# A change to a kernel

A Trainium2 kernel in raw Bass. Each change is traced through the code before it is run; then its result is given, and at the end why.

## The inputs

From the reference program:

~~~python
D_MODEL = 1024
BATCH = 1
SEQ = 512
DEPTH = 2
CHUNK = 64
Q_BLOCK = 128
EPS = 1e-6
GLA_HEADS = 4
GLA_DK = 64
GLA_DV = 128
GLA_RANK = 16
GLA_TAU = 16.0
DSA_HEADS = 4
DSA_HD = 128
IDX_HEADS = 8
IDX_HD = 64
TOPK_MAX = 256
DIFF_HEADS = 4
DIFF_HD = 64
BR_W = 512
N_BRANCH = 3
SIZES = [
    GLA_HEADS * GLA_DK, GLA_HEADS * GLA_DK, GLA_HEADS * GLA_DV, GLA_RANK, BR_W,
    DSA_HEADS * DSA_HD, DSA_HEADS * DSA_HD, DSA_HEADS * DSA_HD,
    IDX_HEADS * IDX_HD, IDX_HD, IDX_HEADS, BR_W,
    DIFF_HEADS * 2 * DIFF_HD, DIFF_HEADS * 2 * DIFF_HD, DIFF_HEADS * 2 * DIFF_HD, BR_W,
    N_BRANCH * D_MODEL,
]
N_IN = int(sum(SIZES))
SPLIT_AT = [int(s) for s in np.cumsum(SIZES)[:-1]]
F32 = jnp.float32
MIX_WIDTH = D_MODEL
POOL_WIDTH = D_MODEL // 2
POOL_WINDOWS = (2, 4, 8, 16)
POOL_GROUPS = len(POOL_WINDOWS)
POOL_GC = POOL_WIDTH // POOL_GROUPS
HEAD_DIM = 64
NSA_HEADS = (MIX_WIDTH - POOL_WIDTH) // HEAD_DIM
KV_GROUPS = 2
CMP_LEN = 32
CMP_STRIDE = 16
def setup_inputs(seed=0):
    out = dict(first_inputs(seed))
    for name, value in second_inputs(seed + 1).items():
        if name != "x":
            out[name + "_2"] = value
    return out
def setup_inputs(seed=0):
    import zlib
    import numpy as np
    out = dict(_drawn_inputs(seed))
    spreads = {}
    factors = {'gla_norm_g': 5.658,
     'dsa_qn_g': 8.0,
     'dsa_kn_g': 8.0,
     'diff_qn_g': 6.488,
     'diff_kn_g': 6.386,
     'diff_lq1': 3.253,
     'diff_lk1': 4.669,
     'b_mod_2': 3.077,
     'norm1_2': 7.665,
     'q_norm_2': 8.0,
     'k_norm_2': 8.0}
    for name, (base, spread) in spreads.items():
        noise = np.random.default_rng([zlib.crc32(name.encode()), seed]).standard_normal(out[name].shape)
        drawn = base * np.exp(spread * noise) if base else spread * noise
        out[name] = __import__('jax').numpy.asarray(drawn.astype(out[name].dtype))
    for name, factor in factors.items():
        out[name] = (out[name] * factor).astype(out[name].dtype)
    return out
~~~

## The kernel

This version passes the check below. Parts that the changes do not touch are left out, as marked.

~~~python
import numpy as np
from contextlib import ExitStack
import concourse.bass as bass
from concourse import mybir
ALU = mybir.AluOpType
ACT = mybir.ActivationFunctionType
F32 = mybir.dt.float32
F32R = mybir.dt.float32r
BF16 = mybir.dt.bfloat16
I32 = mybir.dt.int32
AX = mybir.AxisListType.X
P = 128
DEPTH = 2
T = 512
TILES = T // P
D = 1024
KC = D // P
CHUNK = 64
EPS = 1e-6
NEG = -(2.0 ** 100)
TAKEN = -3.0e38
UNSEEN = -1.0e38
C_GQ, C_GK, C_GV, C_GA, C_GZ = 0, 256, 512, 1024, 1040
C_BQ, C_BK, C_BV, C_IQ, C_IK, C_IW, C_BZ = 1552, 2064, 2576, 3088, 3600, 3664, 3672
C_CQ, C_CK, C_CV, C_CZ, C_GATE = 4184, 4696, 5208, 5720, 6232
GLA_RANK, GLA_DK, GLA_TAU, IDX_HEADS, TOPK = 16, 64, 16.0, 8, 128
E_U, E_Q, E_K, E_V = 0, 512, 1024, 1408
N_V = 408
N_CMP, CMP_LEN, CMP_STRIDE = 31, 32, 16
FF_GROUPS = 8
RING, SPLIT = 6, 5
MODS = 2
WIDTH = [P * (t + 1) for t in range(TILES)]
AT = [sum(WIDTH[:t]) for t in range(TILES)]
MANY = [2, 2, 1, 1]
QUADS = [(t, j, p) for t in range(TILES) for j in range(2) for p in range(0, 4, MANY[t])]
SCRATCH = 4
MOD_STEPS = 48
MOD_FIRST = 61
COLS = {}
def _cols():
    n = 0
    for l in range(DEPTH):
        for name, k in (("norm_g", 8), ("dsa_q", 1), ("dsa_k", 1), ("diff_q", 1), ("diff_k", 1),
                        ("norm1", 8), ("norm2", 8), ("pool_scale", 4)):
            COLS[name, l] = n
            n += k
    return n
N_COLS = _cols()
def unit(name, l, block, col, n, slices, rows=D, w="w_in", row0=0, act="h"):
    quarters, chunks = (1, KC) if name == "small" else (rows // 256, 2)
    return dict(name=name, l=l, block=block, col=col, n=n, slices=slices, quarters=quarters, chunks=chunks,
                w=w, row0=row0, act=act)
def tok(n=512, c0=0):
    return [("tok", t, c0, n) for t in range(TILES)]
def feat(blocks=4, c0=0):
    return [("feat", b, c0 + b * P, P) for b in range(blocks)]
def halves():
    return [(f"feat{half}", b, b * P, P) for half in range(2) for b in range(4)]
FIRST = """
# ... lines 61 to 114 left out
SECOND = """
# ... lines 116 to 145 left out
def steps(order, l, named):
    out = []
    for word in order.split():
        kind, *rest = word.rstrip("/").split(".")
        rest = [int(x) if x.isdigit() else x for x in rest]
        if kind in named:
            out.append(("front" if word.endswith("/") else "sweep", named[kind], *rest))
        elif kind == "evac":
            out.append((kind, named[rest[0]], *rest[1:]))
        else:
            out.append((kind, l, *rest))
    return out
def make_timeline(blocks=(1, 2), layers=DEPTH):
    line, units = [], []
    named = {}
    def sweeps(u):
        units.append(u)
        i = len(units) - 1
        named[u["name"]] = i
        return [("sweep", i, p, q) for p in range(len(u["slices"]) // 2) for q in range(u["quarters"])]
    def norm_head(stage, first, then=[]):
        two = lambda kind, pair: [(kind, stage, 2 * pair), (kind, stage, 2 * pair + 1)]
        stats = lambda pair: two("stats", pair) + [("scale", stage, pair)]
        last = line[-4:]
        if last and all(x[0] == "sweep" for x in last):
            del line[-4:]
            line.extend(stats(0) + last[0:3] + two("turn", 0) + last[3:4] + stats(1))
            line.extend(first[0:3] + two("turn", 1) + first[3:4] + then + first[4:])
        else:
            line.extend(stats(0) + [("columns",)] + two("stats", 1) + two("turn", 0) + [("scale", stage, 1)])
            line.extend(first[0:2] + two("turn", 1) + first[2:4] + [("constants",)] + then + first[4:])
    if 1 in blocks:
        for l in range(layers):
            U = lambda name, col, n, slices, **k: sweeps(unit(name, l, 1, col, n, slices, **k))
# ... lines 180 to 189 left out
            def branch(b):
                for c in range(2):
                    U(f"gate{b}{c}", C_GATE + b * D + c * 512, 512, tok())
                    U(f"br{b}{c}", c * 512, 512, tok(), rows=512, w=f"w_br{b}", act="y")
# ... lines 194 to 203 left out
    if 2 in blocks:
        for l in range(layers):
            U = lambda name, col, n, slices, **k: sweeps(unit(name, l, 2, col, n, slices, **k))
# ... lines 207 to 229 left out
        for n, step in enumerate(line):
# ... lines 231 to 236 left out
        after = {}
# ... lines 238 to 243 left out
        for n, step in enumerate([None] + old):
# ... lines 245 to 248 left out
    for step in line:
# ... lines 250 to 260 left out
MOVED = {"act": """prob_turn.b.0.0>logit_exp.b.0.2 cq.1.1>prob_turn.b.1.1 decay3.2>decay3.3 mix0.0.2>mix0.0.1
# ... lines 262 to 268 left out
def orders(line, units):
    own = {"pe": line}
    for engine, moved in MOVED.items():
        own[engine] = seq = list(line)
        for l in sorted({u["l"] for u in units}):
            named = {u["name"]: i for i, u in enumerate(units) if u["l"] == l}
            for pair in moved.split():
                step, place = (steps(word, l, named)[0] for word in pair.split(">"))
                seq.remove(step)
                seq.insert(seq.index(place) + 1, step)
    return own
class Ledger:
    def __init__(self, known=None):
        self.count, self.events, self.known = {}, {}, known
        self.sems, self.banks, self.last = {}, {}, {}
    def mark(self, sem, *keys, by=1):
        self.sems[sem.name] = sem
        self.count[sem.name] = self.count.get(sem.name, 0) + by
        for key in keys:
            self.note(key, sem)
        return by
    def note(self, key, sem):
        assert key not in self.events, key
        self.events[key] = (sem.name, self.count[sem.name])
    def now(self, sem):
        return self.count[sem.name]
    def at(self, *key):
        if self.known is None:
            return 1
        return self.known.events[key if len(key) > 1 else key[0]][1]
    def place(self, *key):
        if self.known is None:
            return self.any, 1
        name, value = self.known.events[key if len(key) > 1 else key[0]]
        return self.by_name[name], value
ROOTS = 7
BANK_RINGS = {"proj": ((0,), (1,), (2,), (3,)), "aux": ((4,), (5,), (6,)), "out": ((7,),),
              "logit": ((0, 1), (2, 3)), "logit0": ((2, 3),), "low": ((0,), (1,)), "pair": ((4, 5),), "aux6": ((6,),),
              "logit_b": ((4,), (5,)), "logit_c": ((4, 5),), "turn": ((4,), (5,), (6,), (7,))}
def build(nc, a, out, known=None, blocks=(1, 2), layers=DEPTH):
# ... lines 309 to 315 left out
    G = len(stream)
    last_use, unread, first = {}, {}, 0
    for k, step in enumerate(line):
        if step[0] == "sweep":
            last_use[start[step[1]] + step[3]] = k
    for k, step in enumerate(line):
# ... lines 322 to 325 left out
    L = Ledger(known)
    bank_of = known.banks if known else L.banks
    scr_slot, scr_prev, n, holder = {}, {}, 0, {}
    for step in line:
# ... lines 330 to 340 left out
        elif step[0] in ("k_rot", "q_rot", "cmp_key"):
# ... lines 342 to 349 left out
    def y_free(step):
        _, l, m, t = step
        if m == "c":
            return [("turned", ("key_turn", l, "ck", TILES - 1))]
        prev = scr_prev["scr", step]
        return [] if prev is None else [("free", prev)]
    def y_at(l, m, t):
        return ybuf[:, t] if m == "c" else scr[:, scr_slot["scr", ("y_tok", l, m, t)]]
    with ExitStack() as ctx:
        def sb(name, shape, dt=F32):
            return ctx.enter_context(nc.sbuf_tensor(name, shape, dt))
        def semaphore(name):
            return ctx.enter_context(nc.semaphore(name))
        product, act_high, act_result = semaphore("product"), semaphore("act_high"), semaphore("act_result")
        dve_result, pool_low = semaphore("dve_result"), semaphore("pool_low")
        const_loaded, x_loaded, old_x_loaded = semaphore("const_loaded"), semaphore("x_loaded"), semaphore("old_x_loaded")
        first_x_loaded = semaphore("first_x_loaded")
        late_loaded = semaphore("late_loaded")
        vec_loaded, cmp_loaded, rates_loaded = semaphore("vec_loaded"), semaphore("cmp_loaded"), semaphore("rates_loaded")
        mod_loaded, raw_loaded = [semaphore(f"mod_loaded{i}") for i in range(MODS)], [semaphore(f"raw_loaded{i}") for i in range(RING)]
        cmp_w_loaded = semaphore("cmp_w_loaded")
        x_saved, stored = semaphore("x_saved"), semaphore("stored")
        L.any = product
        L.by_name = {sem.name: sem for sem in (product, act_high, act_result, dve_result, pool_low, x_loaded, first_x_loaded, *raw_loaded)}
        mark, note, at, place, now = L.mark, L.note, L.at, L.place, L.now
        xm = sb("xm", [P, TILES, D])
        hTh, hTl = sb("hTh", [P, KC, T], F32R), sb("hTl", [P, KC, T], F32R)
        with nc.sbuf_tensor("yarena", [P, 16 * 256], F32) as yarena:
            pass
        yTh, yTl = sb("yTh", [P, 4, T], F32R), sb("yTl", [P, 4, T], F32R)
        with nc.sbuf_tensor("raw", [P, RING, 2, 512], F32) as raw:
# ... lines 381 to 391 left out
        with nc.sbuf_tensor("arena", [P, 64 * 256], F32) as arena:
# ... lines 393 to 397 left out
        with nc.sbuf_tensor("bands", [P, 640], F32) as bands:
# ... lines 399 to 404 left out
        stat = sb("stat", [P, 8, 32])
        nsm = sb("nsm", [P, 4, 32])
# ... lines 407 to 410 left out
        ps = ctx.enter_context(nc.psum_tensor("ps", [P, 8, 512], F32))
# ... lines 412 to 416 left out
        def region(kb, *shape, of=None):
            n = int(np.prod(shape))
            v = (arena if of is None else of)[:, kb * 256:kb * 256 + n]
            names = "abcd"[:len(shape)]
            if len(shape) > 1:
                v = v.rearrange(f"p ({' '.join(names)}) -> p {' '.join(names)}",
                                **{m: s for m, s in zip(names[1:], shape[1:])})
            return v
# ... lines 425 to 428 left out
        PR = {"b": region(48, 2, 1, 512), "c": region(16, 2, 2, 512)}
        PT = {"b": region(40, 4, 512), "c": region(24, 4, 512)}
# ... lines 431 to 441 left out
        S = region(40, 2, 8, 128)
# ... lines 443 to 446 left out
        kT4, cT, cd, ktk = region(0, 4, T), region(8, 4, T), region(16, 4, 512), region(24, 4, 384)
        rot, qtk, qT8 = region(30, 4, 128), region(32, 4, 512), region(40, 4, T)
        cw, cX = region(0, 2, 16, 64, of=yarena), region(8, 2, 16, 2, 31, of=yarena)
        w2s = region(61, 2, 64)[0:64]
        utk, vt = region(48, 4, 512), region(56, 4, 256)
        V4, cS, PTc = region(60, 2, 64), region(62, 256), tokr[:, :, :].rearrange("p g (n q) -> p g n q", n=4)
        grow, poolw = region(8, D), region(12, 4, P)
        small4 = region(14, 512)
        silk, silv, kcT = small4[:, 0:64], small4[:, 64:320], small4[:, 320:384]
        PP, PP0 = region(32, 2, 2, 512), region(24, 2, 2, 256)
        PPT = [region(0, 4, 2, 4, P, of=yarena), region(16, 4, 2, 4, P)]
        ffacc, grow2 = region(0, TILES, D, of=arena2), region(16, D, of=arena2)
        hgain = glag[:, :, :].rearrange("p l (j n) -> p (l j) n", j=2)
        F = [(yTh, yTl), (f2h, f2l)]
        SS = {"ek": 4, "eq": 5, "bq": 0, "bk": 1, "cq": 2, "ck": 3}
        def q_scale(m, t, h):
            n = parts[m] * (4 * t + h)
            return stat[:, SS[m + "q"], n:n + parts[m]]
        def ppt_free(l, t, j):
            return ("value2", l, t - 1, j) if t else ("turned", ("cmp_turn", l, TILES - 1)) if j else ("hidden", l, 1)
        def prob_of(t, n):
            return (PP if t else PP0)[:, n % 2]
        def ppt_copy(t, j, p, b0):
            if MANY[t] == 2:
                return (PPT[j][:, 0:t + 1, p // 2].rearrange("p c h q -> p c (h q)"), ps[:, b0:b0 + t + 1])
            dst = PPT[j][:, 0:t + 1, p // 2, 2 * (p % 2):2 * (p % 2) + 2].rearrange("p c o q -> p o c q")
            return dst, ps[:, b0:b0 + 2, 0:WIDTH[t]].rearrange("p o (c q) -> p o c q", q=P)
        def piece(buffer, slot, u):
            v = buffer[:, slot].rearrange("p c n -> p (c n)")
            return v.rearrange("p (c n) -> p c n", c=u["chunks"])[:, :, 0:u["n"]]
        def col(name, l, k=0, n=1):
            c = COLS[name, l] + k
            return colT[:, c:c + n]
        def y_parts(step):
            _, l, m, t = step
            y = y_at(l, m, t)
            if m != "a":
                return [(y, ps[:, bank_of.get(("value", l, m, t), 0)], z_[m][:, t])]
            heads = lambda v, odd: v.rearrange("p (n o d) -> p n o d", n=2, o=2)[:, :, odd]
            return [(heads(y, odd), ps[:, bank_of.get((("gla_out", l, t), odd), 0), 0:256].rearrange("p (n d) -> p n d", n=2),
                     heads(z_[m][:, t], odd)) for odd in range(2)]
# ... lines 488 to 494 left out
        def _(sp):
# ... lines 496 to 525 left out
            def load_mod(m):
                l, k = m // MOD_STEPS, m % MOD_STEPS
                if m == 1:
                    sp.wait_ge(dve_result, at("c_act"))
                if m >= MODS:
                    sp.wait_ge(dve_result, at("mod", m - MODS))
                sp.dma_start(modw[:, m % MODS], a["w_mod_2"][l, P * k:P * k + P, :])\
                    .then_inc(mod_loaded[m % MODS], mark(mod_loaded[m % MODS], ("modw", m), by=16))
# ... lines 534 to 536 left out
            for step in line:
# ... lines 538 to 566 left out
                elif step[0] == "layer":
# ... lines 568 to 571 left out
                    elif 1 in blocks:
                        sp.wait_ge(product, at("merged_turned", layers - 1, 0))
                    vl = lambda dst, src: sp.dma_start(dst, src).then_inc(vec_loaded, mark(vec_loaded, by=16))
                    vl(rot, a["rot"].rearrange("(t p) n -> p t n", p=P))
                    if l == 0:
# ... lines 577 to 629 left out
        def _(pe):
            turn = {}
            def bank(ring, key):
                n = turn.get(ring, 0)
                turn[ring] = n + 1
                b = BANK_RINGS[ring][n % len(BANK_RINGS[ring])]
                for x in b:
                    if x in L.last:
                        pe.wait_ge(*place("free", L.last[x]))
                    L.last[x] = key
                L.banks[key] = b[0]
                return ps[:, b[0]:b[0] + 2] if len(b) == 2 else ps[:, b[0]]
            def turn4(dst, src, n=4):
                for c in range(n):
                    last = pe.transpose(dst[:, c * P:(c + 1) * P], src[:, c * P:(c + 1) * P], ident)
                return last
# ... lines 646 to 703 left out
            for step in own["pe"]:
# ... lines 705 to 799 left out
                elif kind == "logits":
                    _, l, m, t, h = step
                    W = WIDTH[t]
# ... lines 803 to 842 left out
                elif kind == "q_rope":
                    _, l, t = step
                    b = bank("aux", step)
                    pe.wait_ge(dve_result, at("roped_q", l, t))
                    turn4(b, tokr[:, t % 2]).then_inc(product, mark(product, ("turned", step)))
                elif kind == "cmp_turn":
# ... lines 849 to 885 left out
                elif kind == "pool_band":
                    _, l, g = step
                    b = bank("aux6", step)
                    pe.wait_ge(vec_loaded, at("rope_loaded", l))
                    for t in range(TILES):
                        pe.wait_ge(act_result, at("utk", l, t))
# ... lines 892 to 928 left out
                elif kind == "pair_logits":
                    _, l, t, j, p = step
                    W = WIDTH[t]
# ... lines 932 to 965 left out
                        last = pe.transpose(b[:, 0, g * P:(g + 1) * P], cS[:, g * P:(g + 1) * P], ident)
                    last.then_inc(product, mark(product, ("turned", step)))
                elif kind == "pair_value":
                    _, l, t, j = step
                    if j == 0:
                        if t == 0:
                            pe.wait_ge(dve_result, at("rooted", l, "eq", 1))
                            pe.wait_ge(dve_result, at("rooted", l, "cmp"))
                        bank("out", ("o", l, t))
                    b = ps[:, L.banks["o", l, t]]
                    if j == 0:
                        pe.wait_ge(act_result, at("PTc", l, t))
                        pe.wait_ge(act_result, at("V4", l))
# ... lines 979 to 998 left out
        def _(act):
            def high(g):
                u = stream[g][0]
                act.wait_ge(*place("raw", g))
                if g >= SPLIT:
                    act.wait_ge(product, at("used", g - SPLIT))
                act.activation(piece(wh, g % SPLIT, u), piece(raw, g % RING, u), ACT.Copy)\
                    .then_inc(act_high, mark(act_high, ("high", g)))
            made, seen_sweep = [0], [next(x for x in line if x[0] == "sweep")]
            def scratch(key):
                if scr_prev[key] is not None:
                    act.wait_ge(*place("free", scr_prev[key]))
                return scr[:, scr_slot[key]]
# ... lines 1012 to 1088 left out
            for step in own["act"]:
# ... lines 1090 to 1106 left out
                elif kind == "stats":
# ... lines 1108 to 1114 left out
                    squared = scr[:, 2 * (t % 2):2 * (t % 2) + 2].rearrange("p a n -> p (a n)") if opening else xn[:, t % 2]
                    act.activation(squared, xm[:, t], ACT.Square, accum_out=stat[:, 7, t:t + 1])\
                        .then_inc(act_result, mark(act_result, ("ss", stage, t)))
                    if opening and t % 2 == 1:
# ... lines 1119 to 1123 left out
                elif kind == "scale":
                    _, stage, pair = step
                    act.wait_ge(dve_result, at("root", step))
                    act.activation(xn[:, 0], xm[:, 2 * pair], ACT.Copy, scale=nsm[:, 3, 0:1])\
                        .then_inc(act_result, mark(act_result, ("xn", stage, 2 * pair)))
                elif kind == "turn":
                    _, stage, t = step
                    for hb in range(2 * (t % 2)):
                        for t2 in (t - 1, t):
                            st = ("turn", stage, t2)
                            act.wait_ge(dve_result, at("h32", st, hb))
                            act.activation(hTh[:, 4 * hb:4 * hb + 4, t2 * P:(t2 + 1) * P],
                                           ps[:, bank_of.get((st, hb), 0)].rearrange("p (c n) -> p c n", c=4), ACT.Copy)\
                                .then_inc(act_result, mark(act_result, ("hh", st, hb)))
                elif kind in ("q_turn", "key_turn"):
                    _, l, m, t = step
                    m = m[0]
                    r = "q" if kind == "q_turn" else "k"
                    dst = (qT if r == "q" else kT)[m][:, :, t * P:(t + 1) * P]
                    name = {"b": "dsa_", "c": "diff_"}[m] + r
                    act.wait_ge(product, at("turned", step))
# ... lines 1145 to 1275 left out
                elif kind == "pair_exp":
# ... lines 1277 to 1284 left out
                    elif n in (4, 5):
                        act.wait_ge(dve_result, at("roped_q", l, TILES - 1))
                    else:
                        act.wait_ge(product, at("prob_turned", l, n - 2))
# ... lines 1289 to 1324 left out
        def _(dve):
            def rsqrt(y, v, room=None, *keys):
                m, n = v.shape[0], v.shape[-1]
                half, tmp, root = nsm[0:m, 2, 0:n], nsm[0:m, 3, 0:n], y if room is None else room[:, 0:n]
                dve.tensor_scalar(root.bitcast(I32), v.bitcast(I32), -0.5, float(0x5f3759df), ALU.mult, ALU.add)\
                    .then_inc(dve_result, mark(dve_result))
                dve.wait_ge(dve_result, now(dve_result))
                dve.tensor_scalar(half, v, -0.5, None, ALU.mult).then_inc(dve_result, mark(dve_result))
                dve.wait_ge(dve_result, now(dve_result))
                for r in range(3):
                    dve.tensor_tensor(tmp, root, half, ALU.mult).then_inc(dve_result, mark(dve_result))
                    dve.wait_ge(dve_result, now(dve_result))
                    dve.tensor_tensor(tmp, tmp, root, ALU.mult).then_inc(dve_result, mark(dve_result))
                    dve.wait_ge(dve_result, now(dve_result))
                    dve.scalar_tensor_tensor(y if r == 2 else root, tmp, 1.5, root, ALU.add, ALU.mult)\
                        .then_inc(dve_result, mark(dve_result, *(keys if r == 2 else ())))
                    dve.wait_ge(dve_result, now(dve_result))
            def evacuate(i, s):
# ... lines 1343 to 1349 left out
                    if s == 0:
                        dve.memset(gaT[64:96, :], 1.0).then_inc(dve_result, mark(dve_result, ("ones_row", l)))
                    dve.wait_ge(act_result, at("small", l, s))
                    dve.tensor_copy(ikT[64:128, 256 * s:256 * s + 256], b[0:64, 0:256])\
                        .then_inc(dve_result, mark(dve_result, ("keys", l, s), free))
                elif name in ("ek", "eq"):
                    nh, c = (4, 0) if name == "ek" else (8, 16)
                    dve.wait_ge(act_result, at("sq", i, s))
                    dve.wait_ge(dve_result, at("h", ("a", l), TILES - 1, 1))
                    dve.tensor_reduce(ps[:, ROOTS, c + idx * nh:c + (idx + 1) * nh],
                                      scr[:, scr_slot[key], 0:64 * nh].rearrange("p (h d) -> p h d", h=nh), AX, ALU.add)\
                        .then_inc(dve_result, mark(dve_result, ("sumsq", l, name, idx), ("free", key)))
                elif name == "ev":
                    dve.wait_ge(act_result, at("gates_tanh", l, idx))
                    dve.tensor_scalar(gts[:, idx], gts[:, idx], 1.0, 0.5, ALU.add, ALU.mult)\
                        .then_inc(dve_result, mark(dve_result, ("gates", l, idx)))
# ... lines 1366 to 1379 left out
                elif name[:2] == "fu":
                    g = int(name[2])
                    t0, n = (0, T) if mode == "feat" else (256 * int(mode[4]), 256)
                    tmp, b = scr[:, scr_slot[key], 0:n], b[:, 0:n]
                    dve.wait_ge(product, at("product", i, s))
                    if scr_prev[key] is not None:
                        dve.wait_ge(*place("free", scr_prev[key]))
                    dve.tensor_scalar(tmp, b, 0.0, None, ALU.max).then_inc(dve_result, mark(dve_result))
                    dve.wait_ge(dve_result, now(dve_result))
                    dve.tensor_tensor(b, b, tmp, ALU.mult).then_inc(dve_result, mark(dve_result, ("relu2", i, s), ("free", key)))
                    dve.wait_ge(dve_result, now(dve_result))
                    dve.wait_ge(act_result, at("fh", i, s))
# ... lines 1392 to 1447 left out
                    dst = xm[:, idx, c * 512:(c + 1) * 512]
                    dve.wait_ge(product, at("product", i, s))
                    dve.wait_ge(old_x_loaded, at("old_x", l, idx))
                    stage = ("n", l + 1) if l + 1 < layers else ("a", 0) if 2 in blocks else "end"
                    fin = [("x", stage, idx)] if c == 1 else []
                    dve.tensor_tensor(dst, b, dst, ALU.add).then_inc(dve_result, mark(dve_result, free, *fin))
            def rotate(x, tmp, table, nh, rows=P):
                for half in range(2):
                    sine = table[:, 64 + 32 * half:96 + 32 * half].unsqueeze(1).to_broadcast([rows, nh, 32])
                    dve.tensor_tensor(tmp[:, :, 32 * half:32 * half + 32], x[:, :, 32 - 32 * half:64 - 32 * half],
                                      sine, ALU.mult).then_inc(dve_result, mark(dve_result))
                    dve.wait_ge(dve_result, now(dve_result))
                dve.tensor_tensor(x, x, table[:, 0:64].unsqueeze(1).to_broadcast([rows, nh, 64]), ALU.mult)\
                    .then_inc(dve_result, mark(dve_result))
                dve.wait_ge(dve_result, now(dve_result))
            for step in own["dve"]:
# ... lines 1464 to 1536 left out
                elif kind == "turn":
# ... lines 1538 to 1540 left out
                    for hb in range(2):
                        pair = []
                        for t2 in (t - 1, t):
# ... lines 1544 to 1547 left out
                            if stage[0] == "n":
                                g = col("norm_g", stage[1], 4 * hb, 4).unsqueeze(2).to_broadcast([P, 4, P])
                                dve.tensor_tensor(v, v, g, ALU.mult).then_inc(dve_result, mark(dve_result, ("h32", st, hb)))
                            else:
                                lo = (0 if stage[0] == "a" else 24) + 4 * hb
                                g = gain[:, 0 if stage[0] == "a" else 1, 4 * hb:4 * hb + 4].unsqueeze(2).to_broadcast([P, 4, P])
                                shift = modT[:, stage[1], lo:lo + 4].unsqueeze(2).to_broadcast([P, 4, P])
                                dve.tensor_tensor(v, v, g, ALU.mult).then_inc(dve_result, mark(dve_result))
                                dve.wait_ge(dve_result, now(dve_result))
# ... lines 1557 to 1563 left out
                elif kind == "rstd":
                    l, name = step[1:3]
                    nh = 4 if name[0] == "b" else 8
                    s = stat[:, SS[name], 0:4 * nh]
                    v = nsm[:, 0, 0:4 * nh]
                    if name[0] == "e":
                        nh, half = {"ek": 8, "eq": 16}[name], step[3]
                        s, c = stat[:, SS[name], nh * half:nh * half + nh], {"ek": 0, "eq": 16}[name] + nh * half
                        v = ps[:, ROOTS, c:c + nh]
                        dve.wait_ge(dve_result, at("sumsq", l, name, 2 * half + 1))
                        dve.tensor_scalar(v, v, 1.0 / 64, EPS, ALU.mult, ALU.add).then_inc(dve_result, mark(dve_result))
                        dve.wait_ge(dve_result, now(dve_result))
                        rsqrt(s, v, ps[:, ROOTS, 64:112], ("rooted", l, name, half))
                        continue
                    dve.wait_ge(dve_result, at("sumsq", l, name, TILES - 1))
                    dve.tensor_scalar(v, s, nh / 512.0, EPS, ALU.mult, ALU.add).then_inc(dve_result, mark(dve_result))
                    dve.wait_ge(dve_result, now(dve_result))
                    if name[1] == "q":
                        rsqrt(nsm[:, 1, 0:4 * nh], v)
                        dve.tensor_scalar(s, nsm[:, 1, 0:4 * nh], float(nh / 512.0) ** 0.5, None, ALU.mult)\
                            .then_inc(dve_result, mark(dve_result, ("rstd", l, name)))
                        dve.wait_ge(dve_result, now(dve_result))
                    else:
                        rsqrt(s, v)
                elif kind == "key_turn":
                    _, l, name, t = step
                    nh = 4 if name[0] == "b" else 8
                    dve.wait_ge(act_result, at("ktok", l, name[0], t))
                    kv = ktok[:, t].rearrange("p (h d) -> p h d", h=nh)
                    r = stat[:, SS[name], t * nh:(t + 1) * nh].unsqueeze(2).to_broadcast([P, nh, 512 // nh])
                    dve.tensor_tensor(kv, kv, r, ALU.mult).then_inc(dve_result, mark(dve_result, ("scaled_key", l, name, t)))
                elif kind == "index":
                    _, l, t, h = step
                    key = step
                    W = WIDTH[t]
# ... lines 1599 to 1750 left out
                elif kind == "gains":
# ... lines 1752 to 1754 left out
                    dve.wait_ge(dve_result, now(dve_result))
                    for j, (name, lo) in enumerate((("norm1", 8), ("norm2", 32))):
                        dve.scalar_tensor_tensor(gain[:, j], modT[:, l, lo:lo + 8], 1.0, col(name, l, 0, 8),
                                                 ALU.add, ALU.mult).then_inc(dve_result, mark(dve_result))
                        dve.wait_ge(dve_result, now(dve_result))
                elif kind in ("k_rot", "q_rot"):
                    _, l, t = step
                    key = ("scr", step)
                    name, nh = ("ek", 4) if kind == "k_rot" else ("eq", 8)
                    x = (ktk if name == "ek" else qtk)[:, t, 0:64 * nh]
                    x3 = x.rearrange("p (h d) -> p h d", h=nh)
                    dve.wait_ge(*place(("ktk", l, t) if name == "ek" else ("qtk", l, t)))
                    dve.wait_ge(vec_loaded, at("rope_loaded", l))
                    r = stat[:, SS[name], t * nh:(t + 1) * nh].unsqueeze(2).to_broadcast([P, nh, 64])
                    dve.tensor_tensor(x3, x3, r, ALU.mult).then_inc(dve_result, mark(dve_result))
                    dve.wait_ge(dve_result, now(dve_result))
                    if name == "eq":
                        dve.scalar_tensor_tensor(x3, x3, 0.125, hgain[:, 0].unsqueeze(1).to_broadcast([P, 8, 64]), ALU.mult, ALU.mult)\
                            .then_inc(dve_result, mark(dve_result))
                        dve.wait_ge(dve_result, now(dve_result))
                    else:
                        x4 = x.rearrange("p (b g d) -> p b g d", b=2, g=2)
                        g = hgain[:, 1:3].unsqueeze(2).to_broadcast([P, 2, 2, 64])
                        dve.tensor_tensor(x4, x4, g, ALU.mult).then_inc(dve_result, mark(dve_result))
                        dve.wait_ge(dve_result, now(dve_result))
                    if scr_prev[key] is not None:
                        dve.wait_ge(*place("free", scr_prev[key]))
                    tmp = scr[:, scr_slot[key], 0:64 * nh].rearrange("p (h d) -> p h d", h=nh)
                    rotate(x3, tmp, rot[:, t], nh)
                    prev = ("turned", (kind[0] + "_rope", l, t - 2)) if t >= 2 else ("turned", ("k_rope", l, t + 2)) if name == "eq" else \
                        ("value2", l - 1, TILES - 1, 0) if l > 0 else None
                    if prev:
                        dve.wait_ge(*place(prev))
                    if name == "eq":
                        dve.tensor_tensor(tokr[:, t % 2].rearrange("p (h d) -> p h d", h=8), x3, tmp, ALU.add)\
                            .then_inc(dve_result, mark(dve_result, ("roped_q", l, t), ("free", key)))
                        dve.wait_ge(dve_result, now(dve_result))
                    else:
                        for half in range(2):
                            dst = tokr[:, t % 2].rearrange("p (h r d) -> p h r d", h=4, r=2)[:, :, half]
                            dve.tensor_tensor(dst, x3, tmp, ALU.add)\
                                .then_inc(dve_result, mark(dve_result, *([("roped_k", l, t), ("free", key)] if half else [])))
                            dve.wait_ge(dve_result, now(dve_result))
                elif kind == "cmp_in":
# ... lines 1799 to 1802 left out
                    for g in range(2):
                        pe_ = peT[:, j:j + 16].unsqueeze(2).to_broadcast([P, 16, 31])
                        dve.tensor_tensor(cX[:, kv, :, g], src[:, :, g], pe_, ALU.add)\
                            .then_inc(dve_result, mark(dve_result, *([("cX", l, kv)] if g else [])))
# ... lines 1807 to 1810 left out
                elif kind == "cmp_hidden":
# ... lines 1812 to 1814 left out
                    for g in range(2):
# ... lines 1816 to 1821 left out
                        else:
                            dst = silv[0:64, P * g:P * g + P].rearrange("p (r n) -> p r n", r=4)[:, :, 0:31]
                            dve.scalar_tensor_tensor(dst, th.unsqueeze(1).to_broadcast([64, 4, 31]), 1.0,
                                                     hid.unsqueeze(1).to_broadcast([64, 4, 31]), ALU.add, ALU.mult)\
                                .then_inc(dve_result, mark(dve_result, *keys))
                            dve.wait_ge(dve_result, now(dve_result))
                elif kind == "cmp_key":
                    _, l = step
                    key = ("scr", step)
                    dve.wait_ge(act_result, at("kc_raw", l))
                    dve.wait_ge(vec_loaded, at("rope_loaded", l))
                    if scr_prev[key] is not None:
                        dve.wait_ge(*place("free", scr_prev[key]))
                    x3 = kcd[0:32, 0:128].rearrange("p (g d) -> p g d", g=2)
                    tmp = scr[0:32, scr_slot[key], 0:128].rearrange("p (g d) -> p g d", g=2)
                    dve.tensor_tensor(tmp, x3, x3, ALU.mult).then_inc(dve_result, mark(dve_result))
                    dve.wait_ge(dve_result, now(dve_result))
                    v, r = ps[0:32, ROOTS, 48:50], nsm[0:32, 1, 0:2]
                    dve.tensor_reduce(v, tmp, AX, ALU.add).then_inc(dve_result, mark(dve_result))
                    dve.wait_ge(dve_result, now(dve_result))
                    dve.tensor_scalar(v, v, 1.0 / 64, EPS, ALU.mult, ALU.add).then_inc(dve_result, mark(dve_result))
                    dve.wait_ge(dve_result, now(dve_result))
                    rsqrt(r, v, ps[0:32, ROOTS, 50:56], ("rooted", l, "cmp"))
                    dve.tensor_tensor(x3, x3, r.unsqueeze(2).to_broadcast([32, 2, 64]), ALU.mult)\
                        .then_inc(dve_result, mark(dve_result))
                    dve.wait_ge(dve_result, now(dve_result))
                    dve.tensor_tensor(x3, x3, hgain[0:32, 3].unsqueeze(1).to_broadcast([32, 2, 64]), ALU.mult)\
                        .then_inc(dve_result, mark(dve_result))
                    dve.wait_ge(dve_result, now(dve_result))
                    rotate(x3, tmp, cmprot[0:32], 2, 32)
                    dve.tensor_tensor(tmp, x3, tmp, ALU.add).then_inc(dve_result, mark(dve_result, ("free", key)))
                    dve.wait_ge(dve_result, now(dve_result))
                    for half in range(2):
                        dst = kcd[0:32, :].rearrange("p (g r d) -> p g r d", g=2, r=2)[:, :, half]
                        dve.tensor_copy(dst, tmp)\
                            .then_inc(dve_result, mark(dve_result, *([("kc_roped", l)] if half else [])))
                        dve.wait_ge(dve_result, now(dve_result))
                elif kind == "pool":
# ... lines 1860 to 1946 left out
INPUTS = ["x", "w_in", "w_br", "w_out", "c_2", "w_mod_2",
# ... lines 1948 to 1955 left out
    def rotation(pos):
        inv = np.float32(10000.0) ** (-np.arange(32, dtype=np.float32) * np.float32(2.0) / np.float32(64))
        ang = pos.astype(np.float32)[:, None] * inv[None, :].astype(np.float32)
        c, s = np.cos(ang), np.sin(ang)
        return np.concatenate([c, c, -s, s], axis=1).astype(np.float32)
# ... lines 1961 to 1992 left out
def program(draft, nc, arrays, result, **options):
    def tensors(nc):
        a = {n: nc.dram_tensor(f"in_{n}_dram", x.shape, mybir.dt.from_np(x.dtype), kind="ExternalInput").ap()
             for n, x in arrays.items()}
        a["x_kept"] = nc.dram_tensor("x_kept", (DEPTH, TILES, P, D), F32, kind="Internal").ap()
        return a, nc.dram_tensor("out_0_dram", result, F32, kind="ExternalOutput").ap()
    known = build(draft, *tensors(draft), **options)
    build(nc, *tensors(nc), known=known, **options)
def kernel(**inputs):
    import concourse.bacc as bacc
    from concourse.bass_utils import run_bass_kernel_spmd
    nc, draft = (bacc.Bacc("TRN2", target_bir_lowering=False, num_devices=1) for _ in range(2))
    arrays = {n: np.ascontiguousarray(inputs[n]) for n in INPUTS} | constants()
    arrays["rate_rows"] = np.concatenate([np.zeros((DEPTH, 8, 256), np.float32), inputs["gla_wa2"], inputs["gla_ba"][:, None]], 1)
    arrays["w_mod_2"] = np.ascontiguousarray(inputs["w_mod_2"].transpose(0, 2, 1))
    arrays |= vectors(inputs)
    program(draft, nc, arrays, arrays["x"].shape)
    r = run_bass_kernel_spmd(nc, [{f"in_{n}_dram": x for n, x in arrays.items()}], core_ids=[0])
    return r.results[0]["out_0_dram"]
~~~

## The check

Each version is built for the chip and then run in the instruction-level simulator with its race detector on. The run must end, and the outputs must be finite and agree with the reference within bounds. A version can fail by a data race, a semaphore race, a deadlock, NaN or inf, wrong values, a read of memory that it has not written, or a refusal by the build. The simulator fills memory that was never written with NaN and refuses most reads of bytes that still belong to an earlier tile.

## Change 1, to the kernel above

~~~diff
--- before.py
+++ after.py
@@ -456,6 +456,7 @@
         PP, PP0 = region(32, 2, 2, 512), region(24, 2, 2, 256)
         PPT = [region(0, 4, 2, 4, P, of=yarena), region(16, 4, 2, 4, P)]
         ffacc, grow2 = region(0, TILES, D, of=arena2), region(16, D, of=arena2)
+        ropes, gains3 = ps[:, ROOTS, 64:320], ps[:, ROOTS, 320:512]
         hgain = glag[:, :, :].rearrange("p l (j n) -> p (l j) n", j=2)
         F = [(yTh, yTl), (f2h, f2l)]
         SS = {"ek": 4, "eq": 5, "bq": 0, "bk": 1, "cq": 2, "ck": 3}
@@ -969,7 +970,7 @@
                     _, l, t, j = step
                     if j == 0:
                         if t == 0:
-                            pe.wait_ge(dve_result, at("rooted", l, "eq", 1))
+                            pe.wait_ge(dve_result, at("roped_q", l, TILES - 1))
                             pe.wait_ge(dve_result, at("rooted", l, "cmp"))
                         bank("out", ("o", l, t))
                     b = ps[:, L.banks["o", l, t]]
@@ -1135,6 +1136,14 @@
                             act.activation(hTh[:, 4 * hb:4 * hb + 4, t2 * P:(t2 + 1) * P],
                                            ps[:, bank_of.get((st, hb), 0)].rearrange("p (c n) -> p c n", c=4), ACT.Copy)\
                                 .then_inc(act_result, mark(act_result, ("hh", st, hb)))
+                elif kind == "layer":
+                    l = step[1]
+                    act.wait_ge(dve_result, at("h", ("a", l), TILES - 1, 1))
+                    act.wait_ge(vec_loaded, at("rope_loaded", l))
+                    act.activation(ropes.rearrange("p (t a n) -> p t a n", t=TILES, a=2),
+                                   rot.rearrange("p t (a n) -> p t a n", n=32)[:, :, 0:4:3], ACT.Copy)
+                    act.activation(gains3, hgain[:, 0:3].rearrange("p j n -> p (j n)"), ACT.Copy)\
+                        .then_inc(act_result, mark(act_result, ("rope_tables", l)))
                 elif kind in ("q_turn", "key_turn"):
                     _, l, m, t = step
                     m = m[0]
@@ -1451,6 +1460,17 @@
                     stage = ("n", l + 1) if l + 1 < layers else ("a", 0) if 2 in blocks else "end"
                     fin = [("x", stage, idx)] if c == 1 else []
                     dve.tensor_tensor(dst, b, dst, ALU.add).then_inc(dve_result, mark(dve_result, free, *fin))
+            def rotate_by_sums(x, tmp, t, nh):
+                turns = ropes.rearrange("p (t a n) -> p t a n", t=TILES, a=2)[:, t]
+                for half, sign in enumerate((-1.0, 1.0)):
+                    sine = turns[:, 1].unsqueeze(1).to_broadcast([P, nh, 32])
+                    dve.scalar_tensor_tensor(tmp[:, :, 32 * half:32 * half + 32], x[:, :, 32 - 32 * half:64 - 32 * half], sign,
+                                             sine, ALU.mult, ALU.mult).then_inc(dve_result, mark(dve_result))
+                    dve.wait_ge(dve_result, now(dve_result))
+                x4 = x.rearrange("p h (a n) -> p (h a) n", a=2)
+                dve.tensor_tensor(x4, x4, turns[:, 0].unsqueeze(1).to_broadcast([P, 2 * nh, 32]), ALU.mult)\
+                    .then_inc(dve_result, mark(dve_result))
+                dve.wait_ge(dve_result, now(dve_result))
             def rotate(x, tmp, table, nh, rows=P):
                 for half in range(2):
                     sine = table[:, 64 + 32 * half:96 + 32 * half].unsqueeze(1).to_broadcast([rows, nh, 32])
@@ -1568,12 +1588,12 @@
                     v = nsm[:, 0, 0:4 * nh]
                     if name[0] == "e":
                         nh, half = {"ek": 8, "eq": 16}[name], step[3]
-                        s, c = stat[:, SS[name], nh * half:nh * half + nh], {"ek": 0, "eq": 16}[name] + nh * half
+                        c = {"ek": 0, "eq": 16}[name] + nh * half
                         v = ps[:, ROOTS, c:c + nh]
                         dve.wait_ge(dve_result, at("sumsq", l, name, 2 * half + 1))
                         dve.tensor_scalar(v, v, 1.0 / 64, EPS, ALU.mult, ALU.add).then_inc(dve_result, mark(dve_result))
                         dve.wait_ge(dve_result, now(dve_result))
-                        rsqrt(s, v, ps[:, ROOTS, 64:112], ("rooted", l, name, half))
+                        rsqrt(v, v, ps[:, ROOTS, 48:64])
                         continue
                     dve.wait_ge(dve_result, at("sumsq", l, name, TILES - 1))
                     dve.tensor_scalar(v, s, nh / 512.0, EPS, ALU.mult, ALU.add).then_inc(dve_result, mark(dve_result))
@@ -1764,23 +1784,24 @@
                     x = (ktk if name == "ek" else qtk)[:, t, 0:64 * nh]
                     x3 = x.rearrange("p (h d) -> p h d", h=nh)
                     dve.wait_ge(*place(("ktk", l, t) if name == "ek" else ("qtk", l, t)))
-                    dve.wait_ge(vec_loaded, at("rope_loaded", l))
-                    r = stat[:, SS[name], t * nh:(t + 1) * nh].unsqueeze(2).to_broadcast([P, nh, 64])
+                    dve.wait_ge(act_result, at("rope_tables", l))
+                    c = {"ek": 0, "eq": 16}[name] + t * nh
+                    r = ps[:, ROOTS, c:c + nh].unsqueeze(2).to_broadcast([P, nh, 64])
                     dve.tensor_tensor(x3, x3, r, ALU.mult).then_inc(dve_result, mark(dve_result))
                     dve.wait_ge(dve_result, now(dve_result))
                     if name == "eq":
-                        dve.scalar_tensor_tensor(x3, x3, 0.125, hgain[:, 0].unsqueeze(1).to_broadcast([P, 8, 64]), ALU.mult, ALU.mult)\
+                        dve.scalar_tensor_tensor(x3, x3, 0.125, gains3[:, 0:64].unsqueeze(1).to_broadcast([P, 8, 64]), ALU.mult, ALU.mult)\
                             .then_inc(dve_result, mark(dve_result))
                         dve.wait_ge(dve_result, now(dve_result))
                     else:
                         x4 = x.rearrange("p (b g d) -> p b g d", b=2, g=2)
-                        g = hgain[:, 1:3].unsqueeze(2).to_broadcast([P, 2, 2, 64])
+                        g = gains3[:, 64:192].rearrange("p (b d) -> p b d", b=2).unsqueeze(2).to_broadcast([P, 2, 2, 64])
                         dve.tensor_tensor(x4, x4, g, ALU.mult).then_inc(dve_result, mark(dve_result))
                         dve.wait_ge(dve_result, now(dve_result))
                     if scr_prev[key] is not None:
                         dve.wait_ge(*place("free", scr_prev[key]))
                     tmp = scr[:, scr_slot[key], 0:64 * nh].rearrange("p (h d) -> p h d", h=nh)
-                    rotate(x3, tmp, rot[:, t], nh)
+                    rotate_by_sums(x3, tmp, t, nh)
                     prev = ("turned", (kind[0] + "_rope", l, t - 2)) if t >= 2 else ("turned", ("k_rope", l, t + 2)) if name == "eq" else \
                         ("value2", l - 1, TILES - 1, 0) if l > 0 else None
                     if prev:
@@ -1836,12 +1857,12 @@
                     tmp = scr[0:32, scr_slot[key], 0:128].rearrange("p (g d) -> p g d", g=2)
                     dve.tensor_tensor(tmp, x3, x3, ALU.mult).then_inc(dve_result, mark(dve_result))
                     dve.wait_ge(dve_result, now(dve_result))
-                    v, r = ps[0:32, ROOTS, 48:50], nsm[0:32, 1, 0:2]
+                    v, r = ps[0:32, ROOTS, 0:2], nsm[0:32, 1, 0:2]
                     dve.tensor_reduce(v, tmp, AX, ALU.add).then_inc(dve_result, mark(dve_result))
                     dve.wait_ge(dve_result, now(dve_result))
                     dve.tensor_scalar(v, v, 1.0 / 64, EPS, ALU.mult, ALU.add).then_inc(dve_result, mark(dve_result))
                     dve.wait_ge(dve_result, now(dve_result))
-                    rsqrt(r, v, ps[0:32, ROOTS, 50:56], ("rooted", l, "cmp"))
+                    rsqrt(r, v, ps[0:32, ROOTS, 2:4], ("rooted", l, "cmp"))
                     dve.tensor_tensor(x3, x3, r.unsqueeze(2).to_broadcast([32, 2, 64]), ALU.mult)\
                         .then_inc(dve_result, mark(dve_result))
                     dve.wait_ge(dve_result, now(dve_result))
~~~

### Trace

1. The hunks, in order.
- `ropes` and `gains3` name bank 7 (`ROOTS`), columns 64:320 and 320:512.
- `pair_value` at t=0, j=0 waits for `roped_q, l, 3` in place of `rooted, l, eq, 1`.
- ACT gains a `layer` step: two copies from `rot` and `hgain` into bank 7, marked `rope_tables`.
- DVE gains `rotate_by_sums`, which reads `ropes`.
- `rstd` for ek/eq leaves its result in PSUM columns 0:48, with room 48:64. The `rooted` keys for ek and eq go.
- `k_rot`/`q_rot` read PSUM for roots, gains and tables, and wait for `rope_tables`.
- `cmp_key` moves from columns 48:50 and 50:56 to 0:2 and 2:4.

2. Shapes of the ACT copies. `rot` is [P,4,128], rows built as `[c, c, -s, s]` of 32 each. The view with n=32 gives a=4, and `0:4:3` picks a=0 (c) and a=3 (s), so the source is [P,4,2,32] = 256 columns. The destination 64:320 is 256 columns with the same view. `hgain[:, 0:3]` read as 64-wide rows gives 192 = 512-320. Both outputs are F32, the 4-byte dtype that the Trainium skill's PSUM page requires of ScalarE writes. The last column is 511, so one bank holds it.

3. Is the rotation the same arithmetic? Old: half 0 multiplies x[32:64] by -s, half 1 multiplies x[0:32] by s. New: `(x * -1.0) * s` for half 0, and `(x * 1.0) * s` for half 1. Cosine: x viewed as (h a) n, 2*nh rows of 32, times c, where the old table held c twice. Head strides 64 and 32 merge. The values are equal.

4. Operand legality. Every new DVE instruction has one PSUM tensor input: `x3 * r`, `x3 * gains3`, `x * sine`, `x4 * turns`. In `rsqrt(v, v, ps[:, ROOTS, 48:64])`, `half` and `tmp` are in `nsm`, and `root` and `v` are in PSUM, never both read by one instruction. y aliases v, but y is written only at r=2, after `half` has taken v. Room: n is 8 for ek and 16 for eq; 48:64 holds 16. The limit of one PSUM input is kept.

5. Column indices. Sums: ek idx*4 fills 0:16, eq 16+idx*8 fills 16:48. `rstd` ek halves start at 0 and 8; eq halves at 16 and 32. `k_rot` t=0 reads 0:4, t=3 reads 12:16; `q_rot` t=0 reads 16:24, t=3 reads 40:48. Each reader matches its writer, and all are DVE steps separated by waits on `dve_result`.

6. Does `cmp_key` destroy live roots? It writes columns 0:4 on partitions 0:32, which hold ek roots of tile 0. This hurts only if the step falls between `rstd` of ek half 0 and `k_rot` of tile 0. The DVE order is in left-out lines. PE keeps a separate wait for `rooted, l, cmp` beside the eq one; on one in-order engine that is needed only if cmp follows eq's second root. This supports a late place for `cmp_key`, after `k_rot` 0. It does not prove it.

7. Can the new PE wait hang? `roped_q` 3 needs `q_rope` 1 turned by PE. If `pair_value` (0,0) stood before `q_rope` 1 in PE order, this would be a cycle. But `pair_value` also waits for `PTc, l, 0`, and `PTc` is a view of all of `tokr`, whose slot t%2 holds roped q until PE's `q_rope` 3 reads it. PTc written earlier would spoil those reads, so `q_rope` 3 already precedes. No new cycle.

8. Does PE overwrite the tables too early? `roped_q` 3 is marked by the last add of `q_rot` 3, after its reads of bank 7. `q_rot` 0 waits for `k_rope` 2 turned and `q_rot` 1 for `k_rope` 3, so every `k_rot` is done. `rooted cmp` covers `cmp_key`. Bank 7 is quiet when PE starts.

9. Does ACT's `layer` step hang on `h`? ACT must pass its own `turn` step for tile 3 before DVE can produce h of tile 3. Is `layer` before the norm head in the line? `norm_head` takes its first branch only when the last four line entries are sweeps, and the other branch adds `columns` and `constants`, which suit only the opening. A `layer` appended just before the head would break that. The parameter `then`, set after both turns and `first[3:4]`, fits `layer`. Its call is left out; on that reading no cycle arises. `rope_loaded` comes from sp's own `layer` step, gated for l=0 by a block 1 event.

10. Is ACT's write to bank 7 ordered with the turn's accesses? Turn allocations number 8 over 4 banks; the last, tile 3 hb 1, lands on bank 7. ACT waits for `h` of tile 3 hb 1, the end of that read.

11. Is it ordered with DVE's sums? `tensor_reduce` into `ps[:, ROOTS, ...]` waits for `sq` and `h` tile 3. ACT's copies wait for the same `h`. If ACT's `sq` of a slice follows `layer` in ACT's order, then the count that DVE awaits includes the `gains3` increment, and the two are ordered. If an ek or eq slice is evacuated before `layer`, nothing orders the pair, and the skill's PSUM page has ACT and DVE on one bank collide even at disjoint columns. The `h` wait in the ek/eq evacuation would be needed if ek or eq were the first unit. The first unit and the place of evacuations are in left-out lines (make_timeline is partly left out), so this stays open.

12. Removed waits and reloads. `k_rot` loses the `vec_loaded` wait, but `rope_tables` follows ACT's own wait for it. ACT's first copy has no increment; the second, behind it on the FIFO queue, carries it. A reload of `rot` for layer 1 comes after uses that depend on `rope_tables`. The printed waiter on `rooted eq` was replaced; no other is printed.

13. Weighing. Arithmetic, shapes, operand rules, the PE guard and the reload all close. The riskiest new access is ACT's write of bank 7 beside DVE's sums, closed by the `sq` count if `layer` precedes the first ek/eq evacuation on ACT; the reuse of columns 0:4 comes next. No printed line shows a fault, so a pass is forecast, with a bank conflict as the chief alternative.

Verdict before the run: it passes the check (chance of passing: 62 in 100).

### Result

The version failed with a data race.

~~~text
PsumBankConflict: PSUM bank conflict (core 0): DVE WRITE(ps) and the earlier Activation WRITE(ps) both use PSUM bank 7, partitions 0-31, and nothing orders them: the earlier instruction is Activation instruction #787 and engine DVE is only synchronized with Activation instructions through #782.
Prior Instruction I-21447 : ACT Activation out=[dt.float32@ps_set+3904:[[4096, 128], [1, 192]]] in=[dt.float32@glag_set:[[256, 128], [1, 192]], 0, 1, 0] func=ActivationFunctionType.Copy  update:S[act_result]++1
Current Instruction I-26312 : DVE TensorReduce wait:S[dve_result]>=1467 out=[dt.float32@ps_set+3584:[[4096, 128], [1, 4]]] in=[dt.float32@scr_set:[[2048, 128], [64, 4], [1, 64]]] op=AluOpType.add axis=AxisListType.X  update:S[dve_result]++1
~~~

## Trying a fix

Step 11 left this case open. DVE instruction I-26312, the `ek` slice 0 sum, knows Activation only through #782, so its `sq` precedes the `gains3` copy, #787. A repair must make each sum wait for `rope_tables`; ACT's order in `MOVED` is not fully printed.

~~~diff
--- before.py
+++ after.py
@@ -1365,4 +1365,5 @@
                     nh, c = (4, 0) if name == "ek" else (8, 16)
                     dve.wait_ge(act_result, at("sq", i, s))
+                    dve.wait_ge(act_result, at("rope_tables", l))
                     dve.wait_ge(dve_result, at("h", ("a", l), TILES - 1, 1))
                     dve.tensor_reduce(ps[:, ROOTS, c + idx * nh:c + (idx + 1) * nh],
~~~

The `rope_tables` count covers both ACT copies, so every `ek` and `eq` sum and every later DVE access to bank 7 follows them. A cycle is the new risk, but the message has #787 run before this sum, so ACT's `layer` step did not need it; the other layer is likely alike. What may have been hidden is `cmp_key` overwriting columns 0:4 before `k_rot` 0, or the later PE wait. A pass is favoured. Chance of passing: 77 in 100.

The patched version passed the check.

The run confirms the order: with the wait, no race remains and no cycle arises. It was not run on a chip. The patch cures the fault and keeps every part of the change. The sums now wait for ACT's copies and, through them, for the table load. "A repair must make each sum wait" asks too much: DVE is in order, so the layer's first sum would do.

## Why change 1 failed

The rule comes from the message and from the Trainium skill's PSUM page: two engines on one bank and quadrant must be ordered, even at disjoint columns.

In the first kernel no ACT `layer` step wrote bank 7, and the `h` wait covered the turn's use.

A chip would be exposed too: the page measures colliding writes as mostly dropped. Whether the two overlap in time is not shown.

The trace in hindsight. Step 11 reached the exact pair but left it open, and step 13 leaned towards a pass: "closed by the `sq` count if `layer` precedes the first ek/eq evacuation on ACT". No printed line gave that order.

A printed line hinted the other way. The reduce already carried `dve.wait_ge(dve_result, at("h", ("a", l), TILES - 1, 1))`, a wait that step 11 itself said would be needed if ek or eq were the first unit. Step 9's own reading put `layer` behind the first steps of `first`, so an early `sq` could well come before it. That rests on left-out lines, but the missing wait on `rope_tables` before the reduce could be read from the printed kernel, since the diff leaves those lines alone.

Step 6's worry about columns 0:4 concerns lines that the patched version keeps. Its passing run showed no wrong values from them; the order itself is in left-out lines. The step's "This hurts only if" was too narrow: columns 0:4 hold the `ek` sum of tile 0 before `rstd`, so a `cmp_key` between that sum and `rstd` would spoil it too. Nor do the two PE waits support a late place for `cmp_key`: both are on `dve_result`, so one of them is spare in either order.

To carry over. When a change makes a second engine access a PSUM bank, check that each access by another engine to the same bank and quadrant is ordered before or after the new one, directly or through other waits. A wait that both engines share does not by itself order one after the other.
